# A change to a kernel

A Trainium2 kernel in raw Bass. Each change is traced through the code before it is run; then its result is given, and at the end why.

## The inputs

From the reference program:

~~~python
D_MODEL = 2048
BATCH = 1
SEQ = 256
DEPTH = 1
N_META = 16
MIX_WIDTH = D_MODEL
POOL_WIDTH = MIX_WIDTH // 2
CONV_WIDTH = MIX_WIDTH - POOL_WIDTH
POOL_WINDOWS = (2, 4, 8, 16)
N_POOL_GROUPS = len(POOL_WINDOWS)
POOL_GROUP_DIM = POOL_WIDTH // N_POOL_GROUPS
CONV_HEADS = 8
CONV_KSIZE = 31
IN_WIDTH = POOL_WIDTH + 2 * CONV_WIDTH
PEER_HEADS = 8
PEER_NKEYS = 128
PEER_EXPERTS = PEER_NKEYS * PEER_NKEYS
PEER_QDIM = 256
PEER_HALF = PEER_QDIM // 2
PEER_TOPK = 16
PEER_ROWS = 16
RMS_EPS = 1e-6
LN_EPS = 1e-5
kernel_name = "hymba_pool_conformer_peer_block"
_drawn_inputs = setup_inputs
def setup_inputs(seed: int = 0) -> dict:
    key = jax.random.key(seed)
    ks = jax.random.split(key, 20)
    f32 = jnp.float32
    D, L = D_MODEL, DEPTH
    def nrm(k, shape, scale):
        return jax.random.normal(k, shape, f32) * scale
    return {
        "x": nrm(ks[0], (BATCH, SEQ, D), 1.0),
        "meta_tokens": nrm(ks[1], (N_META, D), 1.0),
        "mix_norm_g": 1.0 + nrm(ks[2], (L, D), 0.02),
        "w_in": nrm(ks[3], (L, D, IN_WIDTH), D ** -0.5),
        "pool_w": nrm(ks[4], (L, N_POOL_GROUPS, POOL_GROUP_DIM, POOL_GROUP_DIM), POOL_GROUP_DIM ** -0.5),
        "pool_scale": 1.0 + nrm(ks[5], (L, POOL_WIDTH), 0.02),
        "conv_dw_w": nrm(ks[6], (L, CONV_KSIZE, CONV_WIDTH), CONV_KSIZE ** -0.5),
        "conv_dw_b": nrm(ks[7], (L, CONV_WIDTH), 0.02),
        "conv_ln_g": 1.0 + nrm(ks[8], (L, CONV_WIDTH), 0.02),
        "conv_ln_b": nrm(ks[9], (L, CONV_WIDTH), 0.02),
        "conv_pw_w": nrm(ks[10], (L, CONV_WIDTH, CONV_WIDTH), CONV_WIDTH ** -0.5),
        "conv_pw_b": nrm(ks[11], (L, CONV_WIDTH), 0.02),
        "w_out": nrm(ks[12], (L, MIX_WIDTH, D), MIX_WIDTH ** -0.5),
        "ffn_norm_g": 1.0 + nrm(ks[13], (L, D), 0.02),
        "peer_wq": nrm(ks[14], (L, D, PEER_HEADS * PEER_QDIM), D ** -0.5),
        "peer_keys": nrm(ks[15], (L, PEER_HEADS, 2, PEER_NKEYS, PEER_HALF), PEER_HALF ** -0.5),
        "peer_down": nrm(ks[16], (L, PEER_EXPERTS, D), D ** -0.5),
        "peer_up": nrm(ks[17], (L, PEER_EXPERTS, D), 0.5),
        "final_norm_g": 1.0 + nrm(ks[18], (D,), 0.02),
    }
def setup_inputs(seed=0):
    import zlib
    import numpy as np
    out = dict(_drawn_inputs(seed))
    spreads = {}
    factors = {}
    for name, (base, spread) in spreads.items():
        noise = np.random.default_rng([zlib.crc32(name.encode()), seed]).standard_normal(out[name].shape)
        drawn = base * np.exp(spread * noise) if base else spread * noise
        out[name] = __import__('jax').numpy.asarray(drawn.astype(out[name].dtype))
    for name, factor in factors.items():
        out[name] = (out[name] * factor).astype(out[name].dtype)
    return out
~~~

## The kernel

This version passes the check below. Parts that the changes do not touch are left out, as marked.

~~~python
from contextlib import ExitStack
import concourse.bass as bass
from concourse import mybir
P = 128
F32 = mybir.dt.float32
F32R = mybir.dt.float32r
BF16 = mybir.dt.bfloat16
U32 = mybir.dt.uint32
ALU = mybir.AluOpType
ACT = mybir.ActivationFunctionType
AX = mybir.AxisListType
D = 2048
KD = D // P
META, SEQ = 16, 256
T = META + SEQ
TT = SEQ // P
W = 1024
CT = W // P
TAPS = 31
PAD = TAPS - 1 - META
WINDOWS = (2, 4, 8, 16)
HEADS, TOPK, NKEYS = 8, 16, 128
SLOTS = HEADS * TOPK
RMS_EPS, LN_EPS = 1e-6, 1e-5
LOWEST = -3.4028235e38
CHUNK = 1024
PROJ_TILES = 3 * CT
C_CONV = 4 * CT
C_PROJ = 2 * PROJ_TILES
C_PW = CT
C_POOL = 2
C_OUT = 2 * KD
C_WQ = 2 * KD
FRONT = C_PROJ + C_PW + C_POOL + C_OUT + C_WQ
RAW = 4
PIECE = CHUNK // 2
SPLIT = 8
Q_PW = 2 * (C_PROJ - C_CONV)
Q_POOL = Q_PW + 2 * C_PW
Q_OUT = Q_POOL + 2 * C_POOL
Q_WQ = Q_OUT + 2 * C_OUT
Q_DOWN = Q_WQ + 2 * C_WQ
PIECES_WQ = 2 * C_WQ
UP0 = FRONT + 2 * NKEYS
HALF = NKEYS // 2
TOK = 4
PARTS = 3
PLAIN_TILES = 32
ROUTE_TILE = 24
CONV_OPS = TAPS + 1
RANK_OPS = 32
RANK_READ = (6, 16)
TAIL_OPS = 19
STEPS = SEQ // TOK
WARM = 13
V_MIX, V_PS, V_DW, V_DB, V_LG, V_LB, V_PB, V_FFN = 0, 16, 24, 272, 280, 288, 296, 304
V_COLS = 320
def bass_hymba_peer_block(nc, hT_d, x_d, front_d, down_d, up_d, keys_d, vec_d, fg_d, out_d):
    spill_d = nc.dram_tensor("residual", (P, TT, D), F32, kind="Internal").ap()
    base = nc.sbuf_base + (-nc.sbuf_base) % 64
    top = [base]
    def at(name, shape, dt, offset):
        return nc.alloc_sbuf_tensor_at(name, shape, dt, offset=offset)
    def place(name, shape, dt):
        n = 2 if dt == BF16 else 4
        for s in shape[1:]:
            n *= s
        offset = top[0]
        top[0] += n + (-n) % 32
        return at(name, shape, dt, offset), offset
    gated, o_gated = place("gated", [P, NKEYS, SEQ], F32)
    raw, o_raw = place("raw", [P, RAW, CHUNK], F32)
    wh, _ = place("wh", [P, SPLIT, PIECE], F32R)
    wl, _ = place("wl", [P, SPLIT, PIECE], F32R)
    xh, o_xh = place("xh", [P, KD, SEQ], F32R)
    xl, o_xl = place("xl", [P, KD, SEQ], F32R)
# ... lines 77 to 82 left out
    small, _ = place("small", [P, 16], F32)
# ... lines 84 to 88 left out
    ident = at("ident", [P, P], F32, o_ah)
# ... lines 90 to 93 left out
    def early(name, shape, offset, dt=F32):
        return at(name, shape, dt, o_gated + offset)
# ... lines 96 to 112 left out
    res = early("res", [P, TT, D], 98304)
    rstd1 = early("rstd1", [P, T], 116864)
    rstd2 = early("rstd2", [P, SEQ], 118016)
    vec = early("vec", [P, V_COLS], 119040)
    ones = early("ones", [P, P], 120320)
    junk = early("junk", [P, D], 120832)
    xn = early("xn", [P, TT, D], 0)
# ... lines 120 to 134 left out
    res2 = at("res2", [P, TT, D], F32, o_xl)
    fg = at("fg", [P, D], F32, o_xh)
    junk2 = at("junk2", [P, D], F32, o_xh + 8192)
    outb = at("outb", [P, TT, D], F32, o_raw)
    ctx = ExitStack()
    ps = ctx.enter_context(nc.psum_tensor("ps", [P, 8, 512], F32))
    def sem(name):
        return ctx.enter_context(nc.semaphore(name))
    s_hT = [sem(f"hT_loaded{g}") for g in range(4)]
    s_raw = [sem(f"raw_loaded{s}") for s in range(RAW)]
    s_vec, s_x, s_keys, s_fg, s_res2 = sem("vec_loaded"), sem("x_loaded"), sem("keys_loaded"), sem("fg_loaded"), sem("res2_loaded")
    s_spill, s_out = sem("residual_spilled"), sem("out_stored")
    ones_ready, iota_ready, pad_ready, ident_ready = sem("ones_ready"), sem("iota_ready"), sem("pad_ready"), sem("ident_ready")
    front_used, wh_ready, wl_ready, wq_low_ready, piece_used = (
        sem("front_used"), sem("wh_ready"), sem("wl_ready"), sem("wq_low_ready"), sem("piece_used"))
# ... lines 150 to 161 left out
    ssq3, sum3, var3, std3, rs3, xn_ready = sem("ssq3"), sem("sum3"), sem("var3"), sem("std3"), sem("rs3"), sem("xn_ready")
    xT_ps, xh_ready, xl_ready = sem("xT_ps"), sem("xh_ready"), sem("xl_ready")
# ... lines 164 to 169 left out
    var4, std4, rs4, fin = sem("var4"), sem("std4"), sem("rs4"), sem("fin")
    block = ctx.enter_context(nc.Block())
    def chunk(table, index):
        return table[bass.ds(index, 1)].rearrange("a p f -> (a p) f")
    def loads(c):
        return 16 * (c // RAW + 1)
    def gated_tile(i):
        return gated[:, bass.ds(i, 1), :].rearrange("p a t -> p (a t)")
    def bcast(ap, count):
        return ap.rearrange("p (n o) -> p n o", o=1).broadcast_to((P, ap.shape[1], count))
    def raw_piece(q):
        c = C_CONV + q // 2
        return raw[:, c % RAW, q % 2 * PIECE:(q % 2 + 1) * PIECE]
    def low_piece(q):
        return wl[:, q % SPLIT, :], raw_piece(q), wh[:, q % SPLIT, :].bitcast(F32)
    @block.sync
    def _(sp):
        def load_tokens(g):
            sp.dma_start(hT[:, 4 * g:4 * g + 4, :], hT_d[:, 4 * g:4 * g + 4, :]).then_inc(s_hT[g], 16)
        load_tokens(0)
        sp.dma_start(vec[:], vec_d).then_inc(s_vec, 16)
        for c, groups in enumerate(((1, 2), (3,), (), ())):
            sp.dma_start(raw[:, c, :], chunk(front_d, c)).then_inc(s_raw[c], 16)
            for g in groups:
                load_tokens(g)
        with sp.Fori(1, C_CONV // RAW + 1) as it:
            for u in range(RAW):
                sp.wait_ge(front_used, it * RAW + (u + 1 - RAW))
                sp.dma_start(raw[:, u, :], chunk(front_d, it * RAW + u)).then_inc(s_raw[u], 16)
        sp.dma_start(res[:], x_d).then_inc(s_x, 16)
        def after_split(c, it=0):
            q = 2 * (c - RAW - C_CONV) + 2
            sp.wait_ge(wl_ready, it * (2 * RAW) + (q if q <= Q_WQ else q - PIECES_WQ))
        first = C_CONV + RAW
        with sp.Fori(0, (FRONT - C_WQ - first) // RAW) as it:
            for u in range(RAW):
                after_split(first + u, it)
                sp.dma_start(raw[:, u, :], chunk(front_d, it * RAW + (first + u))).then_inc(s_raw[u], 16)
        sp.wait_ge(piece_used, Q_OUT)
        sp.dma_start(keys[:], keys_d).then_inc(s_keys, 16)
        for c in range(first + (FRONT - C_WQ - first) // RAW * RAW, FRONT - C_WQ + RAW):
            after_split(c)
            sp.dma_start(raw[:, c % RAW, :], chunk(front_d, c)).then_inc(s_raw[c % RAW], 16)
        with sp.Fori(1, C_WQ // RAW) as it:
            for u in range(RAW):
                c = FRONT - C_WQ + u
                sp.wait_ge(wq_low_ready, it * (2 * RAW) + (2 * (u - RAW) + 2))
                sp.dma_start(raw[:, c % RAW, :], chunk(front_d, it * RAW + c)).then_inc(s_raw[c % RAW], 16)
        for u in range(RAW):
            sp.wait_ge(wq_low_ready, PIECES_WQ + 2 * (u - RAW) + 2)
            sp.dma_start(raw[:, (FRONT + u) % RAW, :], chunk(down_d, u)).then_inc(s_raw[(FRONT + u) % RAW], 16)
        for table, begin, skip in ((down_d, FRONT, 1), (up_d, UP0, 0)):
            with sp.Fori(skip, 2 * NKEYS // RAW) as it:
                for u in range(RAW):
                    after_split(begin + u + (RAW if skip else 0), it - 1 if skip else it)
                    slot = (begin + u) % RAW
                    sp.dma_start(raw[:, slot, :], chunk(table, it * RAW + u)).then_inc(s_raw[slot], 16)
        for t in range(TT):
            for half in range(2):
                sp.wait_ge(fin, 4 * t + 2 * half + 2)
                cols = slice(half * 1024, (half + 1) * 1024)
                sp.dma_start(out_d[t][:, cols], outb[:, t, cols]).then_inc(s_out, 16)
        sp.wait_ge(s_out, 16 * 2 * TT)
    @block.gpsimd
    def _(pool):
        nc.gpsimd.memset(ones[:], 1.0).then_inc(ones_ready, 1)
        nc.gpsimd.memset(glu[:, :, 0:PAD], 0.0).then_inc(pad_ready, 1)
        nc.gpsimd.iota(iota[:], [[1, P]], base=0, channel_multiplier=0,
                       allow_small_or_imprecise_dtypes=True).then_inc(iota_ready, 1)
        nc.gpsimd.iota(small[:, 0:1], [[0, 1]], base=0, channel_multiplier=1,
                       allow_small_or_imprecise_dtypes=True).then_inc(iota_ready, 1)
        for n, (a, b) in enumerate(((0, 4), (8, 12), (0, 8))):
            pool.wait_ge(*((sq_ready, 2 * n + 2) if n < 2 else (sq_added, 2)))
            nc.gpsimd.tensor_tensor(squares[:, a:a + 4, :], squares[:, a:a + 4, :], squares[:, b:b + 4, :],
                                    ALU.add).then_inc(sq_added, 1)
        for k in range(KD):
            pool.wait_ge(hnh_ready, k + 1)
            nc.gpsimd.tensor_tensor(hnl[:, k, :], hn[:, k, :], hnh[:, k, :].bitcast(F32), ALU.subtract).then_inc(hnl_ready, 1)
        step = 0
        for g, window in enumerate(WINDOWS):
            tiles = slice(2 * g, 2 * g + 2)
            pool.wait_ge(xp_ready, 2 * g + 2)
            if g == 0:
                pool.wait_ge(rs1, 1)
                pool.wait_ge(ssq1, 1)
            nc.gpsimd.tensor_tensor(xp[:, tiles, :], xp[:, tiles, :],
                                    rstd1[:].rearrange("p (a t) -> p a t", a=1).broadcast_to((P, 2, T)),
                                    ALU.mult).then_inc(pool_step, 1)
            step += 1
            pool.wait_ge(pool_step, step)
            src, span = xp, 1
            while span < window:
                dst = sum_b if src is sum_a else sum_a
                lo = 2 * span - 1
                nc.gpsimd.tensor_tensor(dst[:, tiles, lo:T], src[:, tiles, lo:T], src[:, tiles, lo - span:T - span],
                                        ALU.add).then_inc(pool_step, 1)
                step += 1
                pool.wait_ge(pool_step, step)
                src, span = dst, 2 * span
            dst = sum_b if src is sum_a else sum_a
            nc.gpsimd.tensor_scalar(dst[:, tiles, META:T], src[:, tiles, META:T], 1.0 / window, None,
                                    ALU.mult).then_inc(pool_step, 1)
            step += 1
            pool.wait_ge(pool_step, step)
            nc.gpsimd.tensor_tensor(pooled[:, tiles, :], dst[:, tiles, META:T], xp[:, tiles, META:T],
                                    ALU.subtract).then_inc(pooled_ready, 1)
        with pool.Fori(0, 2 * HEADS // 2) as it:
            for u in range(2):
                for part in range(4):
                    q = Q_WQ + 4 * u + part
                    pool.wait_ge(wh_ready, it * 8 + (q + 1))
                    nc.gpsimd.tensor_tensor(*low_piece(q), ALU.subtract).then_inc(wq_low_ready, 1)
    @block.scalar
    def _(act):
# ... lines 284 to 291 left out
        def glu_gate(c, u):
            act.wait_ge(gate_ready, c + 1)
            nc.scalar.activation(sig[:, u, :], sig[:, u, :], ACT.Sigmoid).then_inc(sig_ready, 1)
        def high(q, count, it=0):
            for n in range(q, q + count):
                c = C_CONV + n // 2
                if n % 2 == 0:
                    act.wait_ge(s_raw[c % RAW], it * 16 + loads(c))
                if n >= SPLIT:
                    act.wait_ge(piece_used, it * 8 + (n - SPLIT + 1))
                nc.scalar.activation(wh[:, n % SPLIT, :], raw_piece(n), ACT.Copy).then_inc(wh_ready, 1)
# ... lines 303 to 310 left out
        def keep_xp(n):
            act.wait_ge(piece_used, 4 * (n + 1))
            nc.scalar.activation(xp[:, n, :], ps[:, n % 4, 0:T], ACT.Copy).then_inc(xp_ready, 1)
# ... lines 314 to 353 left out
        for t in range(TT):
            act.wait_ge(res_ready, 2 * t + 2)
            nc.scalar.activation(junk[:, t * 1024:(t + 1) * 1024], res[:, t, 0:1024], ACT.Square,
                                 accum_out=small[:, 8 + 3 * t:9 + 3 * t]).then_inc(half_ssq, 1)
        with act.Fori(5, 2 * C_OUT // 8) as it:
            high(Q_OUT, 8, it)
        high(Q_WQ, 6)
        act.wait_ge(half_ssq, TT)
        nc.scalar.activation(small[:, 1:2], small[:, 0:1], ACT.Sqrt).then_inc(table_ready, 1)
        for w in range(2):
            for t in range(TT):
                n = 2 * w + t
                act.wait_ge(res_ready, 4 + n + 1)
                nc.scalar.activation(junk[:, n * 512:(n + 1) * 512], res[:, t, 1024 + w * 512:1536 + w * 512], ACT.Square,
                                     accum_out=small[:, 9 + 3 * t + w:10 + 3 * t + w]).then_inc(ssq3, 1)
        act.wait_ge(var3, 1)
        nc.scalar.activation(small[:, 2:4], small[:, 2:4], ACT.Sqrt).then_inc(std3, 1)
        high(Q_WQ + 6, 2)
        act.dma_start(spill_d, res[:]).then_inc(s_spill, 16)
        for k in range(KD):
            act.wait_ge(xT_ps, k + 1)
            nc.scalar.activation(xh[:, k, :], ps[:, k % 8, 0:SEQ], ACT.Copy,
                                 scale=vec[:, V_FFN + k:V_FFN + k + 1]).then_inc(xh_ready, 1)
        def query(n, u):
            act.wait_ge(piece_used, n * 4 + (Q_WQ + 4))
            nc.scalar.activation(qT[:, u, :], ps[:, u, 0:SEQ], ACT.Copy).then_inc(q_ready, 1)
        for u in range(2):
            query(u, u)
# ... lines 382 to 387 left out
        def gelu_into(out, i, u):
            act.wait_ge(piece_used, i * 4 + (Q_DOWN + 4))
            nc.scalar.activation(out, ps[:, u, 0:SEQ], ACT.Gelu).then_inc(gelu_ready, 1)
        act.wait_ge(s_spill, 16)
        def direct_tiles(lo, hi):
            with act.Fori(lo // 2, hi // 2) as it:
                for u in range(2):
                    gelu_into(gated_tile(it * 2 + u), it * 2 + u, u)
                    high(Q_DOWN + 8 + 4 * u, 4, it)
# ... lines 397 to 403 left out
        for r in range(2):
            nc.scalar.activation(slot_key[:, r, :], ps[:, 4 + r, 0:SEQ], ACT.Copy).then_inc(slot_ready, 1)
        nc.scalar.activation(slot_gate[:, 0, :], ps[:, 6, 0:SEQ], ACT.Copy).then_inc(slot_ready, 1)
        direct_tiles(ROUTE_TILE, HALF)
        for i in (HALF, HALF + 1):
            gelu_into(gelu[:, i % 2, :], i, i % 2)
            high(Q_DOWN + 8 + 4 * (i % 2), 4, HALF // 2)
        def high_gated(i, u):
            nc.scalar.activation(ah[:, u, :], gated_tile(i), ACT.Copy).then_inc(ah_ready, 1)
        with act.Fori(HALF // 2 + 1, NKEYS // 2 - 1) as it:
            for u in range(2):
# ... lines 415 to 419 left out
            act.wait_ge(tile_ready, i - HALF - 1)
            gelu_into(gelu[:, u, :], i, u)
            high(Q_DOWN + 4 * i + 8, 4)
            if u == 0:
                for n in range(2):
                    high_gated(HALF + n, n)
        act.dma_start(res2[:], spill_d).then_inc(s_res2, 16)
        act.dma_start(fg[:], fg_d).then_inc(s_fg, 16)
        act.wait_ge(tile_ready, NKEYS - HALF)
        act.wait_ge(g_read, 2 * STEPS)
        q_up = Q_DOWN + 4 * NKEYS
        for lo, hi, shift in ((0, HALF // 2 - 1, HALF), (HALF // 2 - 1, NKEYS // 2 - 1, -HALF)):
            with act.Fori(lo, hi) as it:
                for u in range(2):
                    high(q_up + 8 + 4 * u, 4, it)
                    high_gated(it * 2 + (u + 2 + shift), u)
        nc.scalar.activation(small[:, 1:2], small[:, 0:1], ACT.Sqrt).then_inc(table_ready, 1)
        for t in range(TT):
            for w in range(4):
                act.wait_ge(h3_ready, 4 * t + w + 1)
                if t:
                    act.wait_ge(ssq4, w + 1)
                nc.scalar.activation(junk2[:, w * 512:(w + 1) * 512],
                                     res2[:, t, w * 512:(w + 1) * 512], ACT.Square,
                                     accum_out=small[:, 8 + 4 * t + w:9 + 4 * t + w]).then_inc(ssq4, 1)
            act.wait_ge(var4, t + 1)
            nc.scalar.activation(small[:, 6 + t:7 + t], small[:, 6 + t:7 + t], ACT.Sqrt).then_inc(std4, 1)
    @block.tensor
    def _(pe):
# ... lines 449 to 452 left out
        m.then_inc(warm, 1)
        def proj_tile(it, u, first=False):
            for half in range(2):
                c = 2 * u + half
                pe.wait_ge(s_raw[c % RAW], it * 32 + loads(c))
                for k in range(8):
                    kk = 8 * half + k
                    if first:
                        pe.wait_ge(hn_ready, kk + 1)
                    m = matmul(ps[:, u, 0:T], raw[:, c % RAW, k * P:(k + 1) * P], hn[:, kk, :],
                               start=(kk == 0), stop=(kk == KD - 1))
                m.then_inc(front_used, 1)
# ... lines 465 to 476 left out
        def split_products(out, weights, high_x, low_x, start, stop, swap=False):
            slot, cols = weights
            w_h, w_l = wh[:, slot, cols], wl[:, slot, cols]
            for a, b, begin, end in ((w_h, high_x, start, False), (w_h, low_x, False, False), (w_l, high_x, False, stop)):
                m = matmul(out, b, a, start=begin, stop=end) if swap else matmul(out, a, b, start=begin, stop=end)
            return m
        def piece_ready(q, it=0):
            if Q_WQ <= q < Q_DOWN:
                pe.wait_ge(wq_low_ready, it * 8 + (q - Q_WQ + 1))
            else:
                pe.wait_ge(wl_ready, it * 8 + (q + 1 - (PIECES_WQ if q >= Q_DOWN else 0)))
        def block_cols(k):
            return slice(k * P, (k + 1) * P)
# ... lines 490 to 533 left out
        for g in range(len(WINDOWS)):
# ... lines 535 to 537 left out
            for d in range(2):
                m = 2 * g + d
                pe.wait_ge(yl_ready, CT + m - 3)
                for k in range(2):
                    last = split_products(ps[:, m % 4, 0:SEQ], (q % SPLIT, block_cols(2 * d + k)),
                                          pooled_h[:, 2 * g + k, :], pooled_l[:, 2 * g + k, :], k == 0, k == 1)
            last.then_inc(piece_used, 1)
        for half in range(2):
            for n in range(KD):
                k = (n + CT) % KD
                pe.wait_ge(yl_ready, n + 1 if half == 0 else KD)
                for w in range(2):
                    q = Q_OUT + 2 * (half * KD + n) + w
                    piece_ready(q)
                    for t in range(TT):
                        tok = slice(t * P, (t + 1) * P)
                        last = split_products(ps[:, 4 * (1 - half) + 2 * t + w, :], (q % SPLIT, slice(0, PIECE)),
                                              xh[:, k, tok], xl[:, k, tok], n == 0, n == KD - 1, swap=True)
                    last.then_inc(piece_used, 1)
        pe.wait_ge(ident_ready, 1)
        for k in range(KD):
            if k >= 8:
                pe.wait_ge(xl_ready, k - 7)
            for t in range(TT):
                pe.wait_ge(xn_ready, k // 4 * TT + t + 1)
                last = nc.tensor.transpose(ps[:, k % 8, t * P:(t + 1) * P], xn[:, t, k * P:(k + 1) * P], ident[:])
            last.then_inc(xT_ps, 1)
        def query(it, v, first=False):
            if not (first and v < 2):
                pe.wait_ge(q_ready, it * 4 + (v - 1))
            elif v == 0:
                pe.wait_ge(xl_ready, 10)
            for part in range(4):
                q = Q_WQ + 4 * v + part
                piece_ready(q, it * 2)
                for k in range(4):
                    kk = 4 * part + k
                    if first and v == 0:
                        pe.wait_ge(xl_ready, kk + 1)
                    m = split_products(ps[:, v % 2, 0:SEQ], (q % SPLIT, block_cols(k)), xh[:, kk, :], xl[:, kk, :],
                                       kk == 0, kk == KD - 1)
                m.then_inc(piece_used, 1)
        def scores(it, v, first=False):
            head, half = v // 2, v % 2
            pe.wait_ge(q_ready, it * 4 + (v + 1))
            if not first:
                pe.wait_ge(rank, it * (2 * RANK_OPS) + ((head - 2) * RANK_OPS + RANK_READ[half]))
            for t in range(TT):
                key = keys[:, bass.ds(it * 4 + v, 1), :].rearrange("p a n -> p (a n)")
                m = matmul(ps[:, 2 + v, t * P:(t + 1) * P], qT[:, half, t * P:(t + 1) * P], key, start=True, stop=True)
            m.then_inc(score_done, 1)
        query(0, 0, first=True)
        pe.wait_ge(s_keys, 16)
        for v in range(1, 4):
            query(0, v, first=True)
            scores(0, v - 1, first=True)
        def queries(it, first=False):
            query(it, 0)
            scores(it - 1, 3, first=first)
            for v in range(1, 4):
                query(it, v)
                scores(it, v - 1)
        queries(1, first=True)
        with pe.Fori(2, HEADS // 2) as it:
            queries(it)
        scores(HEADS // 2 - 1, 3)
        def down_tile(it, u, first=False, steps=()):
            if not first:
                pe.wait_ge(gelu_ready, it * 2 + (u - 1))
            for part in range(4):
                q = Q_DOWN + 4 * u + part
                piece_ready(q, it)
                for k in range(4):
                    kk = 4 * part + k
                    m = split_products(ps[:, u, 0:SEQ], (q % SPLIT, block_cols(k)), xh[:, kk, :], xl[:, kk, :],
                                       kk == 0, kk == KD - 1)
                m.then_inc(piece_used, 1)
                if part % 2 and part // 2 < len(steps):
                    gate_step(*steps[part // 2])
        def gate_step(s, slot, first=False):
            if not first:
                pe.wait_ge(g_read, s - 1)
            pe.wait_ge(onehot_ready, s + 1)
            for n, part in [(n, part) for n in range(TOK) for part in range(PARTS)]:
                m = matmul(ps[:, 2 + slot, n * HALF:(n + 1) * HALF], one_j[:, slot, :, n],
                           gate_i[:, slot, part, :, n], start=(part == 0), stop=(part == PARTS - 1))
            m.then_inc(g_done, 1)
# ... lines 625 to 647 left out
        def up_part(t, u, part, start=False, stop=False):
            tok = slice(t * P, (t + 1) * P)
            return split_products(ps[:, 4 * t + part, :], ((q_up + 4 * u + part) % SPLIT, slice(0, PIECE)), ah[:, u, tok],
                                  al[u][:, tok], start, stop, swap=True)
        def up_tile(it, u, start=False):
            pe.wait_ge(al_ready, it * 2 + (u + 1))
            for part in range(4):
                piece_ready(q_up + 4 * u + part, it)
                if start:
                    pe.wait_ge(*((gelu_ready, NKEYS - 1 + part) if part < 2 else (g_read, 2 * STEPS)))
                for t in range(TT):
                    m = up_part(t, u, part, start)
                m.then_inc(piece_used, 1)
# ... lines 661 to 674 left out
    def _(dve):
        v_ = nc.vector
# ... lines 677 to 688 left out
        dve.wait_ge(rs1, 1)
        def low(q, count=4, it=0):
            for n in range(q, q + count):
                dve.wait_ge(wh_ready, it * 8 + (n + 1))
                v_.tensor_tensor(*low_piece(n), ALU.subtract).then_inc(wl_ready, 1)
        def conv_tile(c, u, pieces=()):
            dve.wait_ge(front_used, c * 4 + 4)
            v_.tensor_tensor(sig[:, u, :], ps[:, 2 * u + 1, 0:T], rstd1[:], ALU.mult).then_inc(gate_ready, 1)
            value = glu[:, bass.ds(c, 1), PAD:PAD + T].rearrange("p a t -> p (a t)")
            v_.tensor_tensor(value, ps[:, 2 * u, 0:T], rstd1[:], ALU.mult).then_inc(value_ready, 1)
            dve.wait_ge(value_ready, c + 1)
            dve.wait_ge(sig_ready, c + 1)
            v_.tensor_tensor(value, value, sig[:, u, :], ALU.mult).then_inc(glu_ready, 1)
            dve.wait_ge(glu_ready, c + 1)
            acc = cv[:, bass.ds(c, 1), :].rearrange("p a t -> p (a t)")
            for j in range(TAPS):
                x = glu[:, bass.ds(c, 1), j:j + SEQ].rearrange("p a t -> p (a t)")
                w = vec[:, bass.ds(c * TAPS + (V_DW + j), 1)]
                if j in pieces:
                    low(pieces[j], 4)
                if j >= 2:
                    dve.wait_ge(tap_done, c * CONV_OPS + (j - 1))
                if j == 0:
                    ins = v_.tensor_scalar(acc, x, w, vec[:, bass.ds(c + V_DB, 1)], ALU.mult, ALU.add)
                elif j == 1:
                    ins = v_.tensor_scalar(odd[:], x, w, None, ALU.mult)
                else:
                    dst = odd[:] if j % 2 else acc
                    ins = v_.scalar_tensor_tensor(out=dst, in0=x, scalar=w, in1=dst, op0=ALU.mult, op1=ALU.add)
                ins.then_inc(tap_done, 1)
            dve.wait_ge(tap_done, c * CONV_OPS + TAPS)
            v_.tensor_tensor(acc, acc, odd[:], ALU.add).then_inc(tap_done, 1)
            dve.wait_ge(tap_done, c * CONV_OPS + CONV_OPS)
        dve.wait_ge(pad_ready, 1)
        with dve.Fori(0, CT // 2 - 1) as it:
            for u in range(2):
                conv_tile(it * 2 + u, u)
        conv_tile(CT - 2, 0, pieces={27: 0})
        conv_tile(CT - 1, 1, pieces={4: 4, 20: 8})
        low(12, 4)
        dve.wait_ge(mean_done, 1)
        mean = ps[:, 5:6, 0:SEQ].broadcast_to((P, CT, SEQ))
        v_.scalar_tensor_tensor(out=cv[:], in0=mean, scalar=-1.0 / W, in1=cv[:], op0=ALU.mult, op1=ALU.add).then_inc(xc_ready, 1)
        low(16, 8)
        dve.wait_ge(var_done, 1)
# ... lines 734 to 745 left out
        for m in range(CT):
            dve.wait_ge(yh_ready, m + 1)
            v_.scalar_tensor_tensor(out=xl[:, CT + m, :], in0=ps[:, m % 4, 0:SEQ], scalar=vec[:, V_PB + m:V_PB + m + 1],
                                    in1=xh[:, CT + m, :].bitcast(F32), op0=ALU.add, op1=ALU.subtract).then_inc(yl_ready, 1)
            low(Q_PW + 8 + 2 * m, 2)
            if m % 2:
# ... lines 752 to 755 left out
        for m in range(CT):
            dve.wait_ge(yh_ready, CT + m + 1)
            v_.scalar_tensor_tensor(out=xl[:, m, :], in0=ps[:, m % 4, 0:SEQ], scalar=vec[:, V_PS + m:V_PS + m + 1],
                                    in1=xh[:, m, :].bitcast(F32), op0=ALU.mult, op1=ALU.subtract).then_inc(yl_ready, 1)
        low(Q_OUT + 4, 4)
        with dve.Fori(1, 5) as it:
            low(Q_OUT, 8, it)
        dve.wait_ge(s_x, 16)
        def join(half, w, t):
            part = res[:, t, half * 1024 + w * 512:half * 1024 + w * 512 + 512]
            v_.tensor_tensor(part, part, ps[:, 4 * (1 - half) + 2 * t + w, :], ALU.add).then_inc(res_ready, 1)
        dve.wait_ge(piece_used, Q_OUT + 2 * KD)
        for t in range(TT):
            for w in range(2):
# ... lines 770 to 772 left out
        for w in range(2):
            dve.wait_ge(piece_used, Q_WQ - 1 + w)
            for t in range(TT):
                join(1, w, t)
        dve.wait_ge(ssq3, 2 * TT)
        dve.wait_ge(half_ssq, TT)
        v_.tensor_reduce(small[:, 2:4], small[:, 8:14].rearrange("p (t n) -> p t n", t=TT), AX.X, ALU.add).then_inc(sum3, 1)
        dve.wait_ge(sum3, 1)
        v_.tensor_scalar(small[:, 2:4], small[:, 2:4], 1.0 / D, RMS_EPS, ALU.mult, ALU.add).then_inc(var3, 1)
        dve.wait_ge(std3, 1)
        v_.reciprocal(small[:, 2:4], small[:, 2:4]).then_inc(rs3, 1)
        dve.wait_ge(rs3, 1)
        for w in range(4):
            for t in range(TT):
                v_.tensor_scalar(xn[:, t, w * 512:(w + 1) * 512], res[:, t, w * 512:(w + 1) * 512], small[:, 2 + t:3 + t], None,
                                 ALU.mult).then_inc(xn_ready, 1)
        for k in range(KD):
            dve.wait_ge(xh_ready, k + 1)
            v_.scalar_tensor_tensor(out=xl[:, k, :], in0=ps[:, k % 8, 0:SEQ], scalar=vec[:, V_FFN + k:V_FFN + k + 1],
                                    in1=xh[:, k, :].bitcast(F32), op0=ALU.mult, op1=ALU.subtract).then_inc(xl_ready, 1)
        done = [0]
        def ranked(ins):
            ins.then_inc(rank, 1)
            done[0] += 1
            if done[0] >= 2:
                dve.wait_ge(rank, done[0] - 1)
        def top16(values, indices, source, rest):
            for t in range(TT):
                ranked(v_.max(values(t)[:, 0:8], source(t)))
            for t in range(TT):
                ranked(v_.max_index(indices(t)[:, 0:8], values(t)[:, 0:8], source(t)))
            for t in range(TT):
                ranked(v_.match_replace(rest(t), values(t)[:, 0:8], source(t), LOWEST))
            for t in range(TT):
                ranked(v_.max(values(t)[:, 8:16], rest(t)))
            for t in range(TT):
                ranked(v_.max_index(indices(t)[:, 8:16], values(t)[:, 8:16], rest(t)))
        for h in range(HEADS):
            for half in range(2):
                if h == HEADS - 1:
                    low(Q_DOWN + 4 * half, 4)
                dve.wait_ge(score_done, 2 * h + half + 1)
                top16(lambda t: sv[:, t, h, half, :], lambda t: si_u[:, t, h, half, :],
                      lambda t: ps[:, 2 + h % 2 * 2 + half, t * P:(t + 1) * P], lambda t: left[:, t, :])
            for t in range(TT):
                first = bcast(sv[:, t, h, 0, :], TOPK)
                second = sv[:, t, h, 1:2, :].broadcast_to((P, TOPK, TOPK))
                ranked(v_.tensor_tensor(cand[:, t, :].rearrange("p (a b) -> p a b", a=TOPK), first, second, ALU.add))
            top16(lambda t: topv[:, t, h, :], lambda t: pos[:, t, h, :], lambda t: cand[:, t, :], lambda t: cand_left[:, t, :])
            assert done[0] == RANK_OPS * (h + 1)
        dve.wait_ge(rank, RANK_OPS * HEADS)
        def down_low(it, u, parts=range(4)):
            for part in parts:
                low(Q_DOWN + 4 * u + part, 1, it)
        steps = [0]
        def tailed(ins):
            ins.then_inc(tail, 1)
            steps[0] += 1
        flat = "p t h k -> p (t h k)"
        top = topv[:].rearrange("p t h k -> p (t h) k")
        exp_ = route[:, 2].rearrange("p t (h k) -> p (t h) k", h=HEADS)
        v_.tensor_tensor(exp_, top, top[:, :, 0:1].broadcast_to((P, TT * HEADS, TOPK)), ALU.subtract).then_inc(z_ready, 1)
        tailed(v_.tensor_copy(si[:].rearrange("p t h c k -> p (t h c k)"), si_u[:].rearrange("p t h c k -> p (t h c k)")))
        tailed(v_.tensor_scalar(pos_u[:, 0, :], pos[:].rearrange(flat), 4, None, ALU.logical_shift_right))
        tailed(v_.tensor_scalar(pos_u[:, 1, :], pos[:].rearrange(flat), TOPK - 1, None, ALU.bitwise_and))
        dve.wait_ge(tail, 3)
        tailed(v_.tensor_copy(pos_f[:], pos_u[:]))
        for u in range(2):
            down_low(1, u)
        dve.wait_ge(e_ready, 1)
        tailed(v_.tensor_reduce(norm[:, 0, :], exp_, AX.X, ALU.add))
        dve.wait_ge(tail, 5)
        tailed(v_.reciprocal(norm[:, 1, :], norm[:, 0, :]))
        dve.wait_ge(tail, 6)
        tailed(v_.tensor_tensor(exp_, exp_, bcast(norm[:, 1, :], TOPK), ALU.mult))
# ... lines 848 to 866 left out
        def plain(lo, hi):
            with dve.Fori(lo // 2, hi // 2) as it:
                for u in range(2):
                    down_low(it, u)
        def onehots(s, u, half, first=False):
            if not first:
                dve.wait_ge(g_done, s - 1)
            tok = bass.ds((s - (STEPS if half == 0 else 0)) * TOK, TOK)
            first_key, second_key = (slot_key[:, r:r + 1, tok] for r in range(2))
            v_.tensor_tensor(one_i[:, u], iota_tok[:, half * HALF:(half + 1) * HALF, :],
                             first_key.broadcast_to((P, HALF, TOK)), ALU.is_equal).then_inc(eq_ready, 1)
            v_.tensor_tensor(one_j[:, u], iota_tok[:], second_key.broadcast_to((P, P, TOK)), ALU.is_equal).then_inc(eq_ready, 1)
            dve.wait_ge(eq_ready, s * 2 + 2)
            v_.tensor_tensor(gate_i[:, u], one_i[:, u].rearrange("p (a i) t -> p a i t", a=1).broadcast_to((P, PARTS, HALF, TOK)),
                             slot_gate[:, :, tok].rearrange("p r (a t) -> p r a t", a=1).broadcast_to((P, PARTS, HALF, TOK)),
                             ALU.mult).then_inc(onehot_ready, 1)
        def take(s, u, half):
            dve.wait_ge(g_done, s + 1)
            dst = gated[:, half * HALF:(half + 1) * HALF, bass.ds((s - (STEPS if half == 0 else 0)) * TOK, TOK)]
            got = ps[:, 2 + u, 0:TOK * HALF].rearrange("p (t i) -> p i t", t=TOK)
            if half:
                v_.tensor_copy(dst, got).then_inc(g_read, 1)
            else:
                v_.tensor_tensor(dst, dst, got, ALU.mult).then_inc(g_read, 1)
        def meet(i, u):
            dve.wait_ge(gelu_ready, i + 1)
            v_.tensor_tensor(gated_tile(i), gated_tile(i), gelu[:, u, :], ALU.mult).then_inc(tile_ready, 1)
# ... lines 894 to 923 left out
        def low_gated(i, n, u):
            dve.wait_ge(ah_ready, n + 1)
            v_.tensor_tensor(al[u][:], gated_tile(i), ah[:, u, :].bitcast(F32), ALU.subtract).then_inc(al_ready, 1)
        def one_step_tile(it, u):
            down_low(it, u)
            onehots(it * 2 + u, u, 0)
            take(it * 2 + (u - 2), u, 0)
            meet(it * 2 + (u - 1), 1 - u)
# ... lines 932 to 945 left out
        for lo, hi, shift in ((0, HALF // 2 - 1, HALF), (HALF // 2 - 1, NKEYS // 2 - 1, -HALF)):
            with dve.Fori(lo, hi) as it:
                for u in range(2):
                    low(q_up + 8 + 4 * u, 4, it)
                    low_gated(it * 2 + (u + 2 + shift), it * 2 + (u + 2), u)
        dve.wait_ge(s_res2, 16)
        dve.wait_ge(s_fg, 16)
        for t in range(TT):
            for w in range(4):
                dve.wait_ge(quarter_done, 4 * t + w + 1)
                part = res2[:, t, w * 512:(w + 1) * 512]
                v_.tensor_tensor(part, part, ps[:, 4 * t + w, :], ALU.add).then_inc(h3_ready, 1)
            dve.wait_ge(ssq4, 4 * t + 4)
            mean = small[:, 6 + t:7 + t]
            v_.tensor_reduce(mean, small[:, 8 + 4 * t:12 + 4 * t], AX.X, ALU.add).then_inc(sum4, 1)
            dve.wait_ge(sum4, t + 1)
            v_.tensor_scalar(mean, mean, 1.0 / D, RMS_EPS, ALU.mult, ALU.add).then_inc(var4, 1)
            dve.wait_ge(std4, t + 1)
            v_.reciprocal(mean, mean).then_inc(rs4, 1)
            dve.wait_ge(rs4, t + 1)
            for w in range(4):
                cols = slice(w * 512, (w + 1) * 512)
                v_.scalar_tensor_tensor(out=outb[:, t, cols], in0=res2[:, t, cols], scalar=mean, in1=fg[:, cols],
                                        op0=ALU.mult, op1=ALU.mult).then_inc(fin, 1)
    ctx.close()
def kernel(**inputs):
    import numpy as np
    import concourse.bacc as bacc
    from concourse.bass_utils import run_bass_kernel_spmd
    a = {k: np.asarray(v) for k, v in inputs.items()}
    def columns(v, n):
        return v.reshape(n, P).T
    def stationary(w):
        rows, cols = w.shape
        w = w.reshape(rows // (8 * P), 8, P, cols // P, P).transpose(3, 0, 2, 1, 4)
        return w.reshape(-1, P, CHUNK)
    h = np.concatenate([a["meta_tokens"], a["x"][0]], axis=0)
    w_in = a["w_in"][0]
    conv = w_in[:, W:].reshape(D, 2, CT, P).transpose(0, 2, 1, 3).reshape(D, 2 * W)
    w_in = np.concatenate([conv, w_in[:, :W]], axis=1)
    pool_w = a["pool_w"][0].reshape(2, 2, 2, P, 2, P).transpose(0, 3, 1, 4, 2, 5).reshape(2, P, CHUNK)
    w_out = a["w_out"][0].reshape(2, CT, P, 2, CHUNK)[::-1].transpose(3, 0, 1, 2, 4).reshape(-1, P, CHUNK)
    front = np.concatenate([stationary(w_in), stationary(a["conv_pw_w"][0]), pool_w, w_out, stationary(a["peer_wq"][0])])
    assert front.shape[0] == FRONT
    dw = a["conv_dw_w"][0].reshape(TAPS, CT, P).transpose(2, 1, 0).reshape(P, CT * TAPS)
    vec = np.concatenate([
        columns(a["mix_norm_g"][0], KD), columns(a["pool_scale"][0], CT), dw, columns(a["conv_dw_b"][0], CT),
        columns(a["conv_ln_g"][0], CT), columns(a["conv_ln_b"][0], CT), columns(a["conv_pw_b"][0], CT),
        columns(a["ffn_norm_g"][0], KD)], axis=1)
    up = a["peer_up"][0].reshape(2, HALF, P, 2, CHUNK)[::-1].transpose(0, 1, 3, 2, 4).reshape(2 * NKEYS, P, CHUNK)
    arrays = {
        "hT": h.T.reshape(KD, P, T).transpose(1, 0, 2),
        "x": a["x"][0].reshape(TT, P, D).transpose(1, 0, 2),
        "front": front,
        "down": a["peer_down"][0].reshape(NKEYS, P, 2, 8, P).transpose(0, 2, 4, 3, 1).reshape(2 * NKEYS, P, CHUNK),
        "up": up,
        "keys": a["peer_keys"][0].transpose(3, 0, 1, 2).reshape(P, 2 * HEADS, NKEYS),
        "vec": vec,
        "fg": np.broadcast_to(a["final_norm_g"], (P, D)),
    }
    arrays = {f"in_{k}": np.ascontiguousarray(v) for k, v in arrays.items()}
    nc = bacc.Bacc("TRN2", target_bir_lowering=False, num_devices=1, dynamic_dma_scratch_size=1024)
    aps = [nc.dram_tensor(k, v.shape, mybir.dt.from_np(v.dtype), kind="ExternalInput").ap() for k, v in arrays.items()]
    out = nc.dram_tensor("out", (TT, P, D), F32, kind="ExternalOutput").ap()
    bass_hymba_peer_block(nc, *aps, out)
    r = run_bass_kernel_spmd(nc, [arrays], core_ids=[0])
    return r.results[0]["out"].reshape(1, SEQ, D)
~~~

## The check

Each version is built for the chip and then run in the instruction-level simulator with its race detector on. The run must end, and the outputs must be finite and agree with the reference within bounds. A version can fail by a data race, a semaphore race, a deadlock, NaN or inf, wrong values, a read of memory that it has not written, or a refusal by the build. The simulator fills memory that was never written with NaN and refuses most reads of bytes that still belong to an earlier tile.

## Change 1, to the kernel above

~~~diff
--- before.py
+++ after.py
@@ -192,11 +192,17 @@
             sp.dma_start(raw[:, c, :], chunk(front_d, c)).then_inc(s_raw[c], 16)
             for g in groups:
                 load_tokens(g)
-        with sp.Fori(1, C_CONV // RAW + 1) as it:
-            for u in range(RAW):
-                sp.wait_ge(front_used, it * RAW + (u + 1 - RAW))
-                sp.dma_start(raw[:, u, :], chunk(front_d, it * RAW + u)).then_inc(s_raw[u], 16)
-        sp.dma_start(res[:], x_d).then_inc(s_x, 16)
+        def load_rows(part):
+            cols = slice(part * 512, (part + 1) * 512)
+            sp.dma_start(res[:, :, cols], x_d[:, :, cols]).then_inc(s_x, 16)
+        for part in range(4):
+            lo = 1 + 2 * part
+            with sp.Fori(lo, lo + 2) as it:
+                for u in range(RAW):
+                    sp.wait_ge(front_used, it * RAW + (u + 1 - RAW))
+                    sp.dma_start(raw[:, u, :], chunk(front_d, it * RAW + u)).then_inc(s_raw[u], 16)
+            if part < 3:
+                load_rows(part)
         def after_split(c, it=0):
             q = 2 * (c - RAW - C_CONV) + 2
             sp.wait_ge(wl_ready, it * (2 * RAW) + (q if q <= Q_WQ else q - PIECES_WQ))
@@ -205,6 +211,7 @@
             for u in range(RAW):
                 after_split(first + u, it)
                 sp.dma_start(raw[:, u, :], chunk(front_d, it * RAW + (first + u))).then_inc(s_raw[u], 16)
+        load_rows(3)
         sp.wait_ge(piece_used, Q_OUT)
         sp.dma_start(keys[:], keys_d).then_inc(s_keys, 16)
         for c in range(first + (FRONT - C_WQ - first) // RAW * RAW, FRONT - C_WQ + RAW):
@@ -225,11 +232,11 @@
                     slot = (begin + u) % RAW
                     sp.dma_start(raw[:, slot, :], chunk(table, it * RAW + u)).then_inc(s_raw[slot], 16)
         for t in range(TT):
-            for half in range(2):
-                sp.wait_ge(fin, 4 * t + 2 * half + 2)
-                cols = slice(half * 1024, (half + 1) * 1024)
+            for w in range(4):
+                sp.wait_ge(fin, 4 * t + w + 1)
+                cols = slice(w * 512, (w + 1) * 512)
                 sp.dma_start(out_d[t][:, cols], outb[:, t, cols]).then_inc(s_out, 16)
-        sp.wait_ge(s_out, 16 * 2 * TT)
+        sp.wait_ge(s_out, 16 * 4 * TT)
     @block.gpsimd
     def _(pool):
         nc.gpsimd.memset(ones[:], 1.0).then_inc(ones_ready, 1)
@@ -372,7 +379,7 @@
         act.dma_start(spill_d, res[:]).then_inc(s_spill, 16)
         for k in range(KD):
             act.wait_ge(xT_ps, k + 1)
-            nc.scalar.activation(xh[:, k, :], ps[:, k % 8, 0:SEQ], ACT.Copy,
+            nc.scalar.activation(xh[:, k, :], ps[:, 2 + k % 6, 0:SEQ], ACT.Copy,
                                  scale=vec[:, V_FFN + k:V_FFN + k + 1]).then_inc(xh_ready, 1)
         def query(n, u):
             act.wait_ge(piece_used, n * 4 + (Q_WQ + 4))
@@ -423,8 +430,6 @@
             if u == 0:
                 for n in range(2):
                     high_gated(HALF + n, n)
-        act.dma_start(res2[:], spill_d).then_inc(s_res2, 16)
-        act.dma_start(fg[:], fg_d).then_inc(s_fg, 16)
         act.wait_ge(tile_ready, NKEYS - HALF)
         act.wait_ge(g_read, 2 * STEPS)
         q_up = Q_DOWN + 4 * NKEYS
@@ -433,6 +438,9 @@
                 for u in range(2):
                     high(q_up + 8 + 4 * u, 4, it)
                     high_gated(it * 2 + (u + 2 + shift), u)
+            if shift > 0:
+                act.dma_start(res2[:], spill_d).then_inc(s_res2, 16)
+                act.dma_start(fg[:], fg_d).then_inc(s_fg, 16)
         nc.scalar.activation(small[:, 1:2], small[:, 0:1], ACT.Sqrt).then_inc(table_ready, 1)
         for t in range(TT):
             for w in range(4):
@@ -554,26 +562,14 @@
                         last = split_products(ps[:, 4 * (1 - half) + 2 * t + w, :], (q % SPLIT, slice(0, PIECE)),
                                               xh[:, k, tok], xl[:, k, tok], n == 0, n == KD - 1, swap=True)
                     last.then_inc(piece_used, 1)
-        pe.wait_ge(ident_ready, 1)
-        for k in range(KD):
-            if k >= 8:
-                pe.wait_ge(xl_ready, k - 7)
-            for t in range(TT):
-                pe.wait_ge(xn_ready, k // 4 * TT + t + 1)
-                last = nc.tensor.transpose(ps[:, k % 8, t * P:(t + 1) * P], xn[:, t, k * P:(k + 1) * P], ident[:])
-            last.then_inc(xT_ps, 1)
         def query(it, v, first=False):
-            if not (first and v < 2):
+            if not first:
                 pe.wait_ge(q_ready, it * 4 + (v - 1))
-            elif v == 0:
-                pe.wait_ge(xl_ready, 10)
             for part in range(4):
                 q = Q_WQ + 4 * v + part
                 piece_ready(q, it * 2)
                 for k in range(4):
                     kk = 4 * part + k
-                    if first and v == 0:
-                        pe.wait_ge(xl_ready, kk + 1)
                     m = split_products(ps[:, v % 2, 0:SEQ], (q % SPLIT, block_cols(k)), xh[:, kk, :], xl[:, kk, :],
                                        kk == 0, kk == KD - 1)
                 m.then_inc(piece_used, 1)
@@ -586,10 +582,27 @@
                 key = keys[:, bass.ds(it * 4 + v, 1), :].rearrange("p a n -> p (a n)")
                 m = matmul(ps[:, 2 + v, t * P:(t + 1) * P], qT[:, half, t * P:(t + 1) * P], key, start=True, stop=True)
             m.then_inc(score_done, 1)
-        query(0, 0, first=True)
+        pe.wait_ge(ident_ready, 1)
+        for k in range(KD + 6):
+            if k < KD:
+                if k >= 6:
+                    pe.wait_ge(xl_ready, k - 5)
+                for t in range(TT):
+                    pe.wait_ge(xn_ready, k // 4 * TT + t + 1)
+                    last = nc.tensor.transpose(ps[:, 2 + k % 6, t * P:(t + 1) * P], xn[:, t, k * P:(k + 1) * P], ident[:])
+                last.then_inc(xT_ps, 1)
+            kk = k - 6
+            if kk >= 0:
+                q = Q_WQ + kk // 4
+                piece_ready(q)
+                pe.wait_ge(xl_ready, kk + 1)
+                last = split_products(ps[:, 0, 0:SEQ], (q % SPLIT, block_cols(kk % 4)), xh[:, kk, :], xl[:, kk, :],
+                                      kk == 0, kk == KD - 1)
+                if kk % 4 == 3:
+                    last.then_inc(piece_used, 1)
         pe.wait_ge(s_keys, 16)
         for v in range(1, 4):
-            query(0, v, first=True)
+            query(0, v, first=(v == 1))
             scores(0, v - 1, first=True)
         def queries(it, first=False):
             query(it, 0)
@@ -705,7 +718,7 @@
                 x = glu[:, bass.ds(c, 1), j:j + SEQ].rearrange("p a t -> p (a t)")
                 w = vec[:, bass.ds(c * TAPS + (V_DW + j), 1)]
                 if j in pieces:
-                    low(pieces[j], 4)
+                    low(*pieces[j])
                 if j >= 2:
                     dve.wait_ge(tap_done, c * CONV_OPS + (j - 1))
                 if j == 0:
@@ -723,8 +736,8 @@
         with dve.Fori(0, CT // 2 - 1) as it:
             for u in range(2):
                 conv_tile(it * 2 + u, u)
-        conv_tile(CT - 2, 0, pieces={27: 0})
-        conv_tile(CT - 1, 1, pieces={4: 4, 20: 8})
+        conv_tile(CT - 2, 0, pieces={20: (0, 2), 27: (2, 2), 30: (4, 2)})
+        conv_tile(CT - 1, 1, pieces={4: (6, 2), 12: (8, 4)})
         low(12, 4)
         dve.wait_ge(mean_done, 1)
         mean = ps[:, 5:6, 0:SEQ].broadcast_to((P, CT, SEQ))
@@ -760,7 +773,7 @@
         low(Q_OUT + 4, 4)
         with dve.Fori(1, 5) as it:
             low(Q_OUT, 8, it)
-        dve.wait_ge(s_x, 16)
+        dve.wait_ge(s_x, 16 * 4)
         def join(half, w, t):
             part = res[:, t, half * 1024 + w * 512:half * 1024 + w * 512 + 512]
             v_.tensor_tensor(part, part, ps[:, 4 * (1 - half) + 2 * t + w, :], ALU.add).then_inc(res_ready, 1)
@@ -788,7 +801,7 @@
                                  ALU.mult).then_inc(xn_ready, 1)
         for k in range(KD):
             dve.wait_ge(xh_ready, k + 1)
-            v_.scalar_tensor_tensor(out=xl[:, k, :], in0=ps[:, k % 8, 0:SEQ], scalar=vec[:, V_FFN + k:V_FFN + k + 1],
+            v_.scalar_tensor_tensor(out=xl[:, k, :], in0=ps[:, 2 + k % 6, 0:SEQ], scalar=vec[:, V_FFN + k:V_FFN + k + 1],
                                     in1=xh[:, k, :].bitcast(F32), op0=ALU.mult, op1=ALU.subtract).then_inc(xl_ready, 1)
         done = [0]
         def ranked(ins):
@@ -818,6 +831,8 @@
                 first = bcast(sv[:, t, h, 0, :], TOPK)
                 second = sv[:, t, h, 1:2, :].broadcast_to((P, TOPK, TOPK))
                 ranked(v_.tensor_tensor(cand[:, t, :].rearrange("p (a b) -> p a b", a=TOPK), first, second, ALU.add))
+            if h == HEADS - 1:
+                low(Q_DOWN + 8, 4)
             top16(lambda t: topv[:, t, h, :], lambda t: pos[:, t, h, :], lambda t: cand[:, t, :], lambda t: cand_left[:, t, :])
             assert done[0] == RANK_OPS * (h + 1)
         dve.wait_ge(rank, RANK_OPS * HEADS)
@@ -831,14 +846,13 @@
         flat = "p t h k -> p (t h k)"
         top = topv[:].rearrange("p t h k -> p (t h) k")
         exp_ = route[:, 2].rearrange("p t (h k) -> p (t h) k", h=HEADS)
+        down_low(1, 1)
         v_.tensor_tensor(exp_, top, top[:, :, 0:1].broadcast_to((P, TT * HEADS, TOPK)), ALU.subtract).then_inc(z_ready, 1)
         tailed(v_.tensor_copy(si[:].rearrange("p t h c k -> p (t h c k)"), si_u[:].rearrange("p t h c k -> p (t h c k)")))
         tailed(v_.tensor_scalar(pos_u[:, 0, :], pos[:].rearrange(flat), 4, None, ALU.logical_shift_right))
         tailed(v_.tensor_scalar(pos_u[:, 1, :], pos[:].rearrange(flat), TOPK - 1, None, ALU.bitwise_and))
         dve.wait_ge(tail, 3)
         tailed(v_.tensor_copy(pos_f[:], pos_u[:]))
-        for u in range(2):
-            down_low(1, u)
         dve.wait_ge(e_ready, 1)
         tailed(v_.tensor_reduce(norm[:, 0, :], exp_, AX.X, ALU.add))
         dve.wait_ge(tail, 5)
@@ -950,11 +964,12 @@
                     low_gated(it * 2 + (u + 2 + shift), it * 2 + (u + 2), u)
         dve.wait_ge(s_res2, 16)
         dve.wait_ge(s_fg, 16)
-        for t in range(TT):
+        def join_experts(t):
             for w in range(4):
                 dve.wait_ge(quarter_done, 4 * t + w + 1)
                 part = res2[:, t, w * 512:(w + 1) * 512]
                 v_.tensor_tensor(part, part, ps[:, 4 * t + w, :], ALU.add).then_inc(h3_ready, 1)
+        def last_rstd(t):
             dve.wait_ge(ssq4, 4 * t + 4)
             mean = small[:, 6 + t:7 + t]
             v_.tensor_reduce(mean, small[:, 8 + 4 * t:12 + 4 * t], AX.X, ALU.add).then_inc(sum4, 1)
@@ -963,10 +978,18 @@
             dve.wait_ge(std4, t + 1)
             v_.reciprocal(mean, mean).then_inc(rs4, 1)
             dve.wait_ge(rs4, t + 1)
-            for w in range(4):
+        def normalise(t, quarters):
+            for w in quarters:
                 cols = slice(w * 512, (w + 1) * 512)
-                v_.scalar_tensor_tensor(out=outb[:, t, cols], in0=res2[:, t, cols], scalar=mean, in1=fg[:, cols],
+                v_.scalar_tensor_tensor(out=outb[:, t, cols], in0=res2[:, t, cols], scalar=small[:, 6 + t:7 + t], in1=fg[:, cols],
                                         op0=ALU.mult, op1=ALU.mult).then_inc(fin, 1)
+        join_experts(0)
+        last_rstd(0)
+        normalise(0, (0, 1))
+        join_experts(1)
+        normalise(0, (2, 3))
+        last_rstd(1)
+        normalise(1, range(4))
     ctx.close()
 def kernel(**inputs):
     import numpy as np
~~~

### Trace

1. Hunks in order.
 - SP load: `res` arrives as four column quarters on `s_x`, between pairs of chunk trips.
 - `load_rows(3)` follows the split-chunk Fori.
 - Output: eight quarter stores on `fin` and `s_out`.
 - ACT: `xh` read from bank `2 + k % 6`.
 - ACT: `res2` and `fg` DMAs move between the two up loops.
 - PE: transposes move to banks 2 to 7, and query 0 interleaves in bank 0 with a lag of 6.
 - DVE: `low(*pieces[j])` with new piece positions.
 - DVE: wait `16 * 4` on `s_x`; `xl` read from bank `2 + k % 6`.
 - DVE: `low(Q_DOWN + 8, 4)` inside head 7, `down_low(1, 1)` before `z_ready`.
 - DVE: tail split into `join_experts`, `last_rstd`, `normalise`.

2. SP loop bounds. `lo = 1 + 2 * part` gives trips 1-2, 3-4, 5-6, 7-8, the old `Fori(1, 9)`. The waits are unchanged: trip 1 u=0 waits `front_used` 1, trip 4 u=3 waits 16, trip 8 u=3 waits 32. Every chunk still loads once.

3. `s_x` carries four DMAs. Could an intermediate count mislead a reader? The only printed wait is `dve.wait_ge(s_x, 16 * 4)`, the full total, and no other increment exists. The Trainium skill's DMA page warns about two DMAs sharing one semaphore at intermediate counts; a wait for the sum of all does not meet that case. ACT's read of `res` follows `res_ready`, behind this wait.

4. Does `res` now land on bytes still in use? It covers early bytes 98304 to 114688. Previously the DMA followed `front_used` 32; now quarter 0 follows `front_used` 8 (trip 2, u=3), quarter 1 follows 16, quarter 2 follows 24. Of the buffers with printed offsets, `rstd1` starts at 116864, `vec` at 119040, `ones` at 120320, `junk` at 120832, and `xn` ends at 16384: all disjoint. The offsets of `hT`, `hn`, `squares` and `xp` are in lines 96 to 112, left out. `front_used` 2 already implies all of `hn_ready`; whether anything else shares these bytes cannot be decided here.

5. Quarter 3 is issued after the split-chunk loop. Can the later issue starve DVE? That loop waits only on `wl_ready`. Its last trip is number (144-32-36)//4 - 1 = 18, issuing chunks 108 to 111. The last, 111, waits on `wl_ready` 18*8 + 2*(39-4-32)+2 = 152. Q_OUT is 2*16+16+4 = 52, so Q_WQ is 52+128... recomputed: C_PROJ is 48, C_CONV is 32, Q_PW 32, Q_POOL 48, Q_OUT 52, C_OUT 32, Q_WQ 116. FRONT is 48+8+2+32+32 = 122.

6. With those figures the Fori runs (122-32-36)//4 = 13 trips, issuing chunks 36 to 87. Chunk 87 waits on `wl_ready` 12*8 + 8 = 104. DVE must produce 104 `low` pieces before its `s_x` wait. Printed before that wait: `low(Q_OUT + 4, 4)` ends at piece 59, then Fori 1 to 4 with `low(Q_OUT, 8, it)` ends at Q_OUT+39 = 91. So `wl_ready` reaches 92 before `dve.wait_ge(s_x, 64)`, while SP needs 104 before it issues quarter 3.

7. Does that close a cycle? SP's trips: chunk 36+4*it+u waits `it*8 + 2*u + 2`. At `wl_ready` 92, the last admitted wait is it=11, u=1 (88+4 = 92). it=11, u=2 needs 94, and SP stops there. `load_rows(3)` stands behind that Fori, and `res` quarter 3 stays unissued, so `s_x` can reach only 48. DVE sits at `dve.wait_ge(s_x, 16 * 4)`, ahead of every further `low`. DVE is the only engine that increments `wl_ready` in the printed code: Pool's `low_piece` increments `wq_low_ready`.

8. Check the count of 92, since the cycle rests on it. Each `low` increments once per piece, and its argument is the piece index, so coverage through piece n gives n+1. `low(Q_OUT, 8, it)` at it=4 waits `wh_ready` 32+n+1 with n up to Q_OUT+7 = 59, i.e. 92: piece 91. The next pieces start at 92, at it=5, matching ACT's `act.Fori(5, 2 * C_OUT // 8)`, which begins at Q_OUT+40 = 92. ACT places its own `half_ssq` block, waiting on `res_ready` 2 and 4, at that same position, so the first-half joins indeed come between pieces 91 and 92. Lines 770 to 772 lie after the `s_x` wait, and cannot help a wait above them. Lines 752 to 755 come before `low(Q_OUT + 4, 4)`, so they cover pieces up to Q_OUT+3. The sequence is consistent.

9. Is the order in the old version free of this? There `res` was issued before this Fori, so `s_x` filled without `wl_ready`. The new position is what ties them.

10. Remaining places. Transposes: k=6 reuses bank 2 and waits `xl_ready` 1; k=15 in bank 5 waits 10, freeing k=9. `xl` follows `xh_ready`, so both readers are done. Query 0 in bank 0 waits `xl_ready` kk+1; kk=15 uses Q_WQ+3 and gives the fourth `piece_used`. `scores(0, 0)` writes bank 2 after `xl_ready` 16. Query v=1 needs no `q_ready`; v=2 waits 1 and v=3 waits 2.

11. Tail: `fin` rises 1, 2 for t=0 w=0, 1, then 3, 4 after `join_experts(1)`, then 5 to 8, matching `4 * t + w + 1`; `s_out` ends at 128. ACT's t=0 chain needs only `h3_ready` 4 and `var4` 1, both before `join_experts(1)`. `res2` and `fg` are issued later than before, still after `gelu_into` for tile 127.

12. Piece positions: tile 6 now asks for `wh_ready` 6 before `gate_ready` 8, where it asked for 4. Whether ACT makes pieces 4 and 5 before `glu_gate` of tile 7 is in lines 303 to 310, left out. `low(Q_DOWN + 8, 4)` before `z_ready` likewise depends on ACT's place for the exponential, left out. Neither is counted.

13. Weighing. The cycle of steps 6 to 8 holds on every schedule: SP waits for `wl_ready` 94 in order to get through to `load_rows(3)`, and DVE waits for `s_x` 64 before piece 92. It stands on printed lines and constants alone. The unseen overlap of step 4 is only possible. The forecast is a hang: DVE at `s_x`, SP at `wl_ready`, with PE and ACT starved behind them.

Verdict before the run: it deadlocks (chance of passing: 4 in 100).

### Result

The version deadlocked.

~~~text
DeadlockException: Deadlock detected!
simulate(): machine quiescent with 34 timeline(s) still parked — deadlock:
  core 0 I-1021: parked on SemWait { wait: SyncWait { sync_type: semaphore, id: 159, ant_name: Some("res_ready"), wait_mode: sem_ge_imm, wait_value: Some(2), wait_reg: None }, receive_overhead_ns: 8 }
  core 0 I-2975: parked on SemWait { wait: SyncWait { sync_type: semaphore, id: 121, ant_name: Some("wl_ready"), wait_mode: sem_ge_imm, wait_value: Some(93), wait_reg: None }, receive_overhead_ns: 29 }
[cut]
~~~

## Trying a fix

Steps 6 to 8 found it. In the cut message, `res_ready` 2 is ACT's wait for the first-half joins and `wl_ready` 93 is PE's for piece 92; both need DVE past `s_x` 64. Quarter 3 must therefore be issued before SP's split-gated Fori.

~~~diff
--- before.py
+++ after.py
@@ -202,6 +202,5 @@
                     sp.wait_ge(front_used, it * RAW + (u + 1 - RAW))
                     sp.dma_start(raw[:, u, :], chunk(front_d, it * RAW + u)).then_inc(s_raw[u], 16)
-            if part < 3:
-                load_rows(part)
+            load_rows(part)
         def after_split(c, it=0):
             q = 2 * (c - RAW - C_CONV) + 2
@@ -212,5 +211,4 @@
                 after_split(first + u, it)
                 sp.dma_start(raw[:, u, :], chunk(front_d, it * RAW + (first + u))).then_inc(s_raw[u], 16)
-        load_rows(3)
         sp.wait_ge(piece_used, Q_OUT)
         sp.dma_start(keys[:], keys_d).then_inc(s_keys, 16)
~~~

Quarter 3 now follows `front_used` 32, where the old whole load stood, so `s_x` can reach 64 without `wl_ready` 94. Its bytes are as free there as before. Risks remain: the earlier quarters may meet bytes laid out in lines left out, and the moved `low(Q_DOWN + 8, 4)` and `down_low(1, 1)` hang if ACT takes `z_ready` before its first two tiles. The placement of the old `down_low` calls makes the latter unlikely but does not exclude it. Chance of passing: 77 in 100.

The patched version passed the check.

The pass confirms the cure: all four quarters precede the Fori, so `s_x` reaches 64 without `wl_ready` 94 (not run on a chip). Only quarter 3's place after that loop is given up. "must therefore be issued before" is too strong: `join(0, ...)` reads only quarters 0 and 1, so a separate semaphore for the others, awaited before `join(1, ...)`, could serve. The risk weighed over `z_ready` guessed at left-out lines.

## Why change 1 failed

The code decides this: an engine issues in program order, so a load waits behind every wait written ahead of it on its queue. Before the change no `wl_ready` wait stood ahead of the `res` load.

A chip would hang too (not run): the Trainium skill's page on debugging hangs names unsatisfiable semaphore waits as a cause.

The trace in hindsight. The forecast was right, with the real cause; steps 6 to 8 decided it, and their counts hold on a recount.

Step 5 is false: "(144-32-36)//4 - 1 = 18" and "152". FRONT is 122, the last trip is number 12, its last chunk is 87 and the wait is 104. Step 6 corrects both.

Step 8's account of lines 752 to 755 and of lines 770 to 772 rested on left-out lines. Lines 752 to 755 need cover no piece, since the printed `low(Q_PW + 8 + 2 * m, 2)` already ends at piece 55, which is Q_OUT+3. Pieces 24 to 39 must fall to lines 734 to 745, also left out, so step 13's "printed lines and constants alone" goes too far. The run bears out the count of 92: PE is parked at `wl_ready` 93, behind its wait for 92.

The doubts of steps 4 and 12 concern left-out lines. The patched version keeps step 12's lines and issues quarters 0 to 2 where the change put them, so the simulator's pass shows neither doubt coming true there; it settles nothing about a chip.

To carry over. When a load is moved later on an in-order issuing queue, list the waits now ahead of it and count whether the values they need can be reached without any work, on whichever engine, that itself waits for that load.
